# Layer 1 memory key/value fills regrouped, and per-layer ordering of the MLA steps with the output projection's first row units

A Trainium2 kernel in raw Bass, reviewed for correctness before it was run.

## The reference

~~~python
import math
import jax, jax.numpy as jnp
from jax import lax
import numpy as np
D_MODEL = 1024
BATCH = 1
SEQ = 256
DEPTH = 2
CHUNK = 64
N_MEM = 256
MEM_HEADS = 4
MEM_HEAD_DIM = D_MODEL // MEM_HEADS
D_MIX = D_MODEL
POOL_WINDOWS = (2, 4, 8, 16)
POOL_WIDTH = D_MIX // 4
POOL_GROUP = POOL_WIDTH // len(POOL_WINDOWS)
QK_NOPE = 128
QK_ROPE = 64
V_HEAD = 128
MLA_HEADS = (D_MIX - POOL_WIDTH) // V_HEAD
Q_LORA = 256
KV_LORA = 128
ROPE_BASE = 10000.0
D_FF = 2816
Q_BLOCK = 128
D_IN = POOL_WIDTH + Q_LORA + KV_LORA + QK_ROPE
ALPHA = (2 * DEPTH) ** 0.25
BETA = (8 * DEPTH) ** -0.25
LN_EPS = 1e-5
RMS_EPS = 1e-6
NEG_INF = -1e30
kernel_name = 'hybrid_pool_mla_macaron_deepnorm'
def layer_norm(x, g, b):
    xf = x.astype(jnp.float32)
    mu = jnp.mean(xf, axis=-1, keepdims=True)
    var = jnp.mean(jnp.square(xf - mu), axis=-1, keepdims=True)
    y = (xf - mu) * lax.rsqrt(var + LN_EPS) * g.astype(jnp.float32) + b.astype(jnp.float32)
    return y.astype(x.dtype)
def rms_norm(x, g):
    xf = x.astype(jnp.float32)
    y = xf * lax.rsqrt(jnp.mean(jnp.square(xf), axis=-1, keepdims=True) + RMS_EPS)
    return (y * g.astype(jnp.float32)).astype(x.dtype)
def swiglu(x, w13, w2):
    gate, up = jnp.split(x @ w13, 2, axis=-1)
    return (jax.nn.silu(gate) * up) @ w2
def rope(x, positions):
    half = QK_ROPE // 2
    inv_freq = ROPE_BASE ** (-jnp.arange(half, dtype=jnp.float32) / half)
    ang = positions.astype(jnp.float32)[..., None] * inv_freq
    ang = ang.reshape(ang.shape[:2] + (1,) * (x.ndim - 3) + (half,))
    cos, sin = jnp.cos(ang), jnp.sin(ang)
    xf = x.astype(jnp.float32)
    x1, x2 = xf[..., :half], xf[..., half:]
    out = jnp.concatenate([x1 * cos - x2 * sin, x2 * cos + x1 * sin], axis=-1)
    return out.astype(x.dtype)
def pool_mixer(u, pool_w, pool_scale):
    B, S, _ = u.shape
    uf = u.astype(jnp.float32)
    cs = jnp.cumsum(uf, axis=1)
    t = jnp.arange(S)
    means = []
    for g, w in enumerate(POOL_WINDOWS):
        csg = cs[..., g * POOL_GROUP:(g + 1) * POOL_GROUP]
        prev = jnp.pad(csg[:, :S - w], ((0, 0), (w, 0), (0, 0)))
        cnt = jnp.minimum(t + 1, w).astype(jnp.float32)[None, :, None]
        means.append((csg - prev) / cnt)
    d = (jnp.concatenate(means, axis=-1) - uf).astype(u.dtype)
    d = d.reshape(B, S, len(POOL_WINDOWS), POOL_GROUP)
    y = jnp.einsum('bsgc,gcd->bsgd', d, pool_w).reshape(B, S, POOL_WIDTH)
    return y * pool_scale
def mla_mixer(c_q, c_kv, k_pe, positions, q_norm_g, w_uq, kv_norm_g, w_ukv):
    B, S, _ = c_q.shape
    H = MLA_HEADS
    q = (rms_norm(c_q, q_norm_g) @ w_uq).reshape(B, S, H, QK_NOPE + QK_ROPE)
    q = jnp.concatenate([q[..., :QK_NOPE], rope(q[..., QK_NOPE:], positions)], axis=-1)
    kv = (rms_norm(c_kv, kv_norm_g) @ w_ukv).reshape(B, S, H, QK_NOPE + V_HEAD)
    k_nope, v = kv[..., :QK_NOPE], kv[..., QK_NOPE:]
    k_rot = rope(k_pe, positions)
    k = jnp.concatenate([k_nope, jnp.broadcast_to(k_rot[:, :, None, :], (B, S, H, QK_ROPE))], axis=-1)
    scale = (QK_NOPE + QK_ROPE) ** -0.5
    nb = S // Q_BLOCK
    q_blocks = q.reshape(B, nb, Q_BLOCK, H, QK_NOPE + QK_ROPE).transpose(1, 0, 2, 3, 4)
    q_idx = jnp.arange(S).reshape(nb, Q_BLOCK)
    k_chunk = jnp.arange(S) // CHUNK
    def attend(args):
        qb, qi = args
        s = jnp.einsum('bqhd,bkhd->bhqk', qb, k, preferred_element_type=jnp.float32) * scale
        mask = (qi[:, None] // CHUNK) >= k_chunk[None, :]
        s = jnp.where(mask[None, None], s, NEG_INF)
        p = jax.nn.softmax(s, axis=-1).astype(v.dtype)
        return jnp.einsum('bhqk,bkhd->bqhd', p, v)
    o = lax.map(attend, (q_blocks, q_idx))
    return o.transpose(1, 0, 2, 3, 4).reshape(B, S, H * V_HEAD)
def memory_cross_attention(x, mem, wq, wkv, wo):
    B, S, _ = x.shape
    q = (x @ wq).reshape(B, S, MEM_HEADS, MEM_HEAD_DIM)
    k, v = jnp.split(mem @ wkv, 2, axis=-1)
    k = k.reshape(B, mem.shape[1], MEM_HEADS, MEM_HEAD_DIM)
    v = v.reshape(B, mem.shape[1], MEM_HEADS, MEM_HEAD_DIM)
    s = jnp.einsum('bshd,bmhd->bhsm', q, k, preferred_element_type=jnp.float32) * MEM_HEAD_DIM ** -0.5
    p = jax.nn.softmax(s, axis=-1).astype(v.dtype)
    o = jnp.einsum('bhsm,bmhd->bshd', p, v).reshape(B, S, D_MODEL)
    return o @ wo
def setup_inputs(seed: int = 0) -> dict:
    key = jax.random.key(seed)
    ks = jax.random.split(key, 24)
    def nrm(k, shape, scale):
        return jax.random.normal(k, shape, jnp.float32) * scale
    x = nrm(ks[0], (BATCH, SEQ, D_MODEL), 1.0)
    mem = nrm(ks[1], (BATCH, N_MEM, D_MODEL), 1.0)
    start = jax.random.randint(ks[2], (BATCH, 1), 0, 8192, dtype=jnp.int32)
    positions = (start + jnp.arange(SEQ, dtype=jnp.int32)[None, :]).astype(jnp.int32)
    L = DEPTH
    return {
        'x': x,
        'mem': mem,
        'positions': positions,
        'ln_g': 1.0 + nrm(ks[3], (L, 4, D_MODEL), 0.05),
        'ln_b': nrm(ks[4], (L, 4, D_MODEL), 0.02),
        'ffn1_w13': nrm(ks[5], (L, D_MODEL, 2 * D_FF), D_MODEL ** -0.5),
        'ffn1_w2': nrm(ks[6], (L, D_FF, D_MODEL), BETA * D_FF ** -0.5),
        'w_in': nrm(ks[7], (L, D_MODEL, D_IN), D_MODEL ** -0.5),
        'pool_w': nrm(ks[8], (L, len(POOL_WINDOWS), POOL_GROUP, POOL_GROUP), POOL_GROUP ** -0.5),
        'pool_scale': 1.0 + nrm(ks[9], (L, POOL_WIDTH), 0.1),
        'q_norm_g': 1.0 + nrm(ks[10], (L, Q_LORA), 0.05),
        'w_uq': nrm(ks[11], (L, Q_LORA, MLA_HEADS * (QK_NOPE + QK_ROPE)), Q_LORA ** -0.5),
        'kv_norm_g': 1.0 + nrm(ks[12], (L, KV_LORA), 0.05),
        'w_ukv': nrm(ks[13], (L, KV_LORA, MLA_HEADS * (QK_NOPE + V_HEAD)), KV_LORA ** -0.5),
        'w_out': nrm(ks[14], (L, D_MIX, D_MODEL), BETA * D_MIX ** -0.5),
        'mem_wq': nrm(ks[15], (L, D_MODEL, D_MODEL), D_MODEL ** -0.5),
        'mem_wkv': nrm(ks[16], (L, D_MODEL, 2 * D_MODEL), D_MODEL ** -0.5),
        'mem_wo': nrm(ks[17], (L, D_MODEL, D_MODEL), BETA * D_MODEL ** -0.5),
        'ffn2_w13': nrm(ks[18], (L, D_MODEL, 2 * D_FF), D_MODEL ** -0.5),
        'ffn2_w2': nrm(ks[19], (L, D_FF, D_MODEL), BETA * D_FF ** -0.5),
    }
def reference(x, mem, positions, ln_g, ln_b, ffn1_w13, ffn1_w2, w_in, pool_w, pool_scale,
              q_norm_g, w_uq, kv_norm_g, w_ukv, w_out, mem_wq, mem_wkv, mem_wo,
              ffn2_w13, ffn2_w2):
    for l in range(DEPTH):
        x = layer_norm(ALPHA * x + 0.5 * swiglu(x, ffn1_w13[l], ffn1_w2[l]), ln_g[l, 0], ln_b[l, 0])
        h = x @ w_in[l]
        o0 = POOL_WIDTH
        o1 = o0 + Q_LORA
        o2 = o1 + KV_LORA
        u_pool, c_q, c_kv, k_pe = h[..., :o0], h[..., o0:o1], h[..., o1:o2], h[..., o2:]
        y_pool = pool_mixer(u_pool, pool_w[l], pool_scale[l])
        y_mla = mla_mixer(c_q, c_kv, k_pe, positions, q_norm_g[l], w_uq[l],
                          kv_norm_g[l], w_ukv[l])
        y_mix = jnp.concatenate([y_pool, y_mla], axis=-1) @ w_out[l]
        x = layer_norm(ALPHA * x + y_mix, ln_g[l, 1], ln_b[l, 1])
        y_mem = memory_cross_attention(x, mem, mem_wq[l], mem_wkv[l], mem_wo[l])
        x = layer_norm(ALPHA * x + y_mem, ln_g[l, 2], ln_b[l, 2])
        x = layer_norm(ALPHA * x + 0.5 * swiglu(x, ffn2_w13[l], ffn2_w2[l]), ln_g[l, 3], ln_b[l, 3])
    return x
_drawn_inputs = setup_inputs
def setup_inputs(seed=0):
    import zlib
    import numpy as np
    out = dict(_drawn_inputs(seed))
    spreads = {}
    factors = {'pool_scale': 2.667, 'q_norm_g': 8.0, 'kv_norm_g': 8.0}
    for name, (base, spread) in spreads.items():
        noise = np.random.default_rng([zlib.crc32(name.encode()), seed]).standard_normal(out[name].shape)
        drawn = base * np.exp(spread * noise) if base else spread * noise
        out[name] = __import__('jax').numpy.asarray(drawn.astype(out[name].dtype))
    for name, factor in factors.items():
        out[name] = (out[name] * factor).astype(out[name].dtype)
    return out
~~~

## The kernel before

This version passed the check below.

Parts that the change does not touch are left out, as marked.

~~~python
import math
from contextlib import ExitStack
import numpy as np
import concourse.bass as bass
from concourse import mybir
F32 = mybir.dt.float32
F32R = mybir.dt.float32r
I32 = mybir.dt.int32
ALU = mybir.AluOpType
ACT = mybir.ActivationFunctionType
AX = mybir.AxisListType
P = 128
POOL_WINDOWS = (2, 4, 8, 16)
CHUNK = 64
MEM_HEADS = 4
QK_NOPE, QK_ROPE, V_HEAD = 128, 64, 128
ROPE_BASE = 10000.0
LN_EPS, RMS_EPS, NEG_INF = 1e-5, 1e-6, -1e30
UNIT = 1024
RAW = 6
SLOTS = 6
HALVES = 2
BANKS = 4
BLOCK = 32
STEPS = 2
EARLY, PAD = 16, 8
C_ID, C_EARLY, C_WIDE, C_THIN, C_FREQ, C_HALF = 0, 128, 160, 162, 164, 196
C_ALL = 197
# ... lines 29 to 33 left out
ROUND = 1.5 * 2.0 ** 23
PI_IN = 3.1415925
# ... lines 36 to 47 left out
class Plan:
    def __init__(self):
        self.at, self.done, self.units_by = {}, {}, []
        self.n = dict(units=0, items=0)
    def section(self, name, marks):
        self.at[name] = dict(self.n)
        for mark in marks:
            for what in mark:
                if what == "U":
                    self.done["unit", self.n["units"]] = len(self.units_by) + 1
                    self.n["units"] += 1
                elif what == "I":
                    self.done["item", self.n["items"]] = len(self.units_by) + 1
                    self.n["items"] += 1
                else:
                    self.done[what] = len(self.units_by) + 1
            self.units_by.append(self.n["units"])
    def __getitem__(self, name):
        return self.at[name]
def trunk(nc, a, consts, out):
    L, D, F2 = a["ffn1_w13"].shape
    S = a["x"].shape[1]
    F = F2 // 2
    KT, TB, FT = D // P, S // P, F // P
    H = a["w_ukv"].shape[2] // (QK_NOPE + V_HEAD)
    Q_LORA, KV_LORA = a["w_uq"].shape[1], a["w_ukv"].shape[1]
    POOL_W = len(POOL_WINDOWS) * 64
    assert (S, D, FT, H, Q_LORA, KV_LORA) == (256, 1024, 22, 6, 256, 128)
    ALPHA = (2 * L) ** 0.25
    MLA_SCALE = (QK_NOPE + QK_ROPE) ** -0.5
    MEM_SCALE = (D // MEM_HEADS) ** -0.5
    PAIRS = H // 2
    SMALL = L * len(POOL_WINDOWS)
    ROW_W = Q_LORA + KV_LORA + QK_ROPE
    HALF = QK_ROPE // 2
    ROWS_TAIL, FFN_TAIL, TURN_IN_ROWS = 5, 4, 3
    FS = FT // 2
    LOOPS = (FS - 3) // STEPS
    LOOP_UNITS = 6 * STEPS
    LOOP_ITEMS = 2 * STEPS
    LOOP_MARKS = 6 * STEPS
    BLOCK_TURNED = FS - 1
    assert LOOPS * STEPS == FS - 3 and LOOP_UNITS % SLOTS == 0 and LOOP_UNITS % RAW == 0
    assert LOOP_ITEMS % BANKS == 0 and FFN_TAIL == 4
    FILL = {
        (0, "ln0"): [(0, 0)], (0, "rsqrt"): [(0, 4)], (0, "pt0"): [(0, 1)],
        (0, "pt1"): [(0, 2)], (0, "ln1"): [(0, 3)], (0, "soft"): [(0, 6)], (0, "pt"): [], (0, "ln2"): [(1, 0)],
        (0, "ln3"): [(1, 1)],
        (1, "ln0"): [(1, 2)], (1, "rsqrt"): [(1, 3)], (1, "pt0"): [(1, 4)],
        (1, "pt1"): [(1, 5)], (1, "ln1"): [(1, 6)], (1, "soft"): [(1, 7)], (1, "pt"): [], (1, "ln2"): [], (1, "ln3"): []}
    MLA_ORDER = [("score", 0), ("exp", 0), ("score", 1), ("exp", 1), ("scale", 0), ("scale", 1), ("fill", "pt0"),
                 ("pt", 0), ("score", 2), ("pv", 0), ("pt", 1), ("exp", 2), ("scale", 2), ("fill", "pt1"), ("pv", 1), ("pt", 2), ("rows", 0), ("pv", 2)]
    MEM_SCORES = [("score", 0), ("score", 1), ("scale", 0), ("scale", 1), ("fill", "soft")]
    MEM_ORDER = (MEM_SCORES + [("pt", 0), ("pt", 1), ("fill", "pt"), ("pt", 2), ("pt", 3)]
                 + [("pv", i) for i in range(MEM_HEADS)])
    assert L == 2 and not FILL[1, "pt"] and not FILL[1, "ln2"]
    WIDE = {(0, 4), (0, 6)}
    plan = Plan()
    UI, ITEM, UNIT_ = ["U", "I"], ["I"], ["U"]
    def plan_fill(l, place, inside=()):
        assert len(FILL[l, place]) == 1 or not inside
        for part in FILL[l, place]:
            if part in WIDE:
                plan.section(("kv", *part), [UNIT_, UNIT_, ITEM, UNIT_, UI])
                continue
            plan.section(("kv", *part), [UNIT_, *inside, UI])
            plan.n["items"] += freed_by_fill(l, place) - 1
    def first_turn_in_fill(e):
        return e % 4 in (0, 3)
    def freed_by_fill(l, place):
        return 2 if (l, place) in ((0, "ln2"), (0, "ln3")) else 1
    def turns_in_rows(e):
        return e % 4 == 2 and not FILL[e // 4, "ln2"]
    def plan_rows(name, e, begun=0):
        first = turned(4 + 2 * e) if turns_in_rows(e) else []
        plan.section(name, [UNIT_] * (KT - ROWS_TAIL - begun) + [[("y", e, 0)], [("half y", e)]]
                     + [UNIT_] * TURN_IN_ROWS + first + [UNIT_] * (ROWS_TAIL - 1 - TURN_IN_ROWS) + [["U", ("y", e, 1)]])
    def plan_turn(job):
        plan.section(("turn", job), turned(job))
    def turned(job):
        return [[("turned", job, c)] for c in range(HALVES)]
# ... lines 129 to 138 left out
    def plan_ffn(l, w):
        e = 4 * l + 3 * w
        assert plan.n["items"] % 2 == 0
        if e == 0:
            marks = [UNIT_] * 3 + [["U", "I", "I"]]
        else:
            marks = turned(second_turn(e)) + [ITEM] + [UNIT_] * 3 + [UI]
        for s in range(1, FS):
            marks += [UNIT_] * 2 + ([[("hidden", e, 0)]] if e == 0 and s == 1 else [])
            marks += [UNIT_, ["U", "I", "I"]] + [UNIT_] * (2 * (s < FS - 1))
        held = e == 4 * L - 1
        plan.section(("ffn", l, w), marks + [[("hidden", e, FS - 1)]] + [UNIT_] * (not held) + [[("y", e, 0)], [("half y", e)]]
                     + [UNIT_] * (2 + held) + [["U", ("y", e, 1)]])
    for l in range(L):
        plan_ffn(l, 0)
        plan_norm(4 * l, l, "ln0")
        plan.section(("win", l), turned(5 + 8 * l) + [ITEM] + [UNIT_] * 3 + [UI])
        plan.section(("winpool", l), [UNIT_])
        for b in range(TB):
            plan.section(("turned rows", l, b), [ITEM])
        plan.section(("winpool's rest", l), [UI])
        plan.section(("uqC", l), [ITEM, UI])
        plan_fill(l, "rsqrt")
        plan.section(("kn", l), [ITEM] * 2 + [UI])
        plan.section(("uqA", l), [ITEM, UI])
        plan.section(("turned q", l), [ITEM] * 2)
        plan.section(("uqB", l), [UI])
        plan.section(("v", l), [ITEM] * 3 + [UI])
        plan.section(("pool", l), [[("pool", l)]])
        for step, i in MLA_ORDER:
            if step == "fill":
                plan_fill(l, i)
            elif step == "rows":
                plan.section(("wout", l), [UNIT_] * 2)
            elif step not in ("exp", "scale"):
                plan.section((step, l, i), {"score": [[("score", l, i)]], "pt": [ITEM] * 2, "pv": [ITEM]}[step])
        plan_rows(("wout's rest", l), 4 * l + 1, 2)
        plan_norm(4 * l + 1, l, "ln1")
        plan.section(("wq", l), [UNIT_, UI] * (KT // 2))
        for step, i in MEM_ORDER:
            if step == "fill":
                plan_fill(l, i)
            elif step != "scale":
                plan.section(("m" + step, l, i), {"score": [[("mscore", l, i)]], "pt": [[("mpt", l, i)]], "pv": [ITEM]}[step])
        plan_rows(("wo", l), 4 * l + 2)
        plan_norm(4 * l + 2, l, "ln2")
        plan_ffn(l, 1)
        if l < L - 1:
            plan_norm(4 * l + 3, l, "ln3")
    done = plan.done
    UNITS = plan.n["units"]
    def first_of_stage(e):
        return plan[(("win", e // 4), ("wq", e // 4), ("ffn", e // 4, 1), ("ffn", e // 4 + 1, 0))[e % 4]]["units"]
    slot, last_user, free_after = [], [], []
    latest = [k - SLOTS for k in range(SLOTS)] + [-1] * 4
    last_ffn = plan["ffn", L - 1, 1]["units"]
    for n in range(UNITS):
        usable = list(range(SLOTS))
# ... lines 197 to 200 left out
        for l in range(L):
            if plan["v", l]["units"] <= n < plan["wout", l]["units"] + 4:
                usable.remove(4)
            if plan["win", l]["units"] + 5 <= n < plan["wout", l]["units"] + 5:
                usable.remove(5)
        k = min(usable, key=lambda k: latest[k])
        for l in range(L):
            if 4 <= k < SLOTS and latest[k] < plan["wout", l]["units"] <= n:
                after = done["item", plan["pv", l, PAIRS - 1]["items"]]
        slot.append(k)
        last_user.append(latest[k])
# ... lines 212 to 263 left out
    with ExitStack() as ctx:
        def sb(name, shape, dt=F32):
            return ctx.enter_context(nc.sbuf_tensor(name, shape, dt))
        def sem(name):
            return ctx.enter_context(nc.semaphore(name))
# ... lines 269 to 291 left out
        ps = ctx.enter_context(nc.psum_tensor("ps", [P, 8, 512], F32))
# ... lines 293 to 354 left out
        ROWSUM = [[st[:, 12 * b + c:12 * b + c + 1] for c in range(2)] for b in range(2)]
        SQUARES = [st[:, 12 * b + 2:12 * b + 3] for b in range(2)]
        NEGMEAN = [st[:, 12 * b + 3:12 * b + 4] for b in range(2)]
        centered = [tmp[:, b * D:(b + 1) * D] for b in range(2)]
        VEPS = [st[:, 30 + 4 * b:31 + 4 * b] for b in range(2)]
        RSTD = [st[:, 31 + 4 * b:32 + 4 * b] for b in range(2)]
        SUMSQ = [st[:, 84 + 2 * b:86 + 2 * b] for b in range(2)]
        MS, RMS = ([st[:, q + 2 * b:q + 2 + 2 * b] for b in range(2)] for q in (88, 92))
        MX, NEGM, SUM, REC = ([st[:, 36 + 12 * q + 4 * i:40 + 12 * q + 4 * i] for i in range(3)] for q in range(4))
# ... lines 364 to 462 left out
        def _(pe):
# ... lines 464 to 475 left out
            def take_bank(m, it=None):
                if m >= BANKS:
                    pe.wait_ge(bank_free, plus(m - BANKS + 1, it, LOOP_ITEMS))
            def unit_split(n, it=None):
                pe.wait_ge(lo_done, plus(n + 1, it, LOOP_UNITS))
# ... lines 481 to 502 left out
            def row_block(n, act, b, first, last_unit, halves=range(2), terms=range(3)):
# ... lines 504 to 508 left out
                return last
            def row_unit(n, act, first=False, it=None):
                unit_split(n, it)
                for b in range(TB):
# ... lines 513 to 538 left out
            def turn(job, src, b, e=None):
                for c in range(HALVES):
                    if e is not None:
                        pe.wait_ge(norm_done, normed(e, b, c))
                    turn_half(job, src, b, c)
            def fill(l, place, inside=None, between=None):
                for l, i in FILL[l, place]:
                    u, m = plan["kv", l, i]["units"], plan["kv", l, i]["items"]
# ... lines 547 to 592 left out
            def ffn(l, w):
# ... lines 594 to 685 left out
                def wait_hidden(s, it=None):
                    if by_blocks(e, s):
                        pe.wait_ge(hidden_lo, plus(blocks + s, it, STEPS))
                    else:
                        pe.wait_ge(bank_free, m + 2 * s + 2)
                def down(s, it=None):
                    wait_hidden(s, it)
# ... lines 693 to 727 left out
            def mix(l):
# ... lines 729 to 750 left out
                def turn_rows(b):
                    m = plan["turned rows", l, b]["items"]
                    take_bank(m)
                    pe.wait_ge(bank_free, at["win"]["items"] + b + 1)
                    for k in range(4):
                        last = nc.tensor.transpose(bank(m)[:, k * P:(k + 1) * P], row_of[b][:, k * P:(k + 1) * P], ident)
# ... lines 757 to 771 left out
                for b in range(TB):
                    pe.wait_ge(bank_free, plan["turned rows", l, b]["items"] + 1)
                    take_bank(m + b)
                    for k in range(2):
# ... lines 776 to 778 left out
                    reach(last, ("item", m + b), *([("unit", n)] if b else []))
                fill(l, "rsqrt")
                c_q = [cq[:, k] for k in range(2)]
                items_of("kn", 6, lambda i: [i * P], [cq[:, 2]])
# ... lines 783 to 786 left out
                    pe.wait_ge(rope_rows, TB * l + b + 1)
                    for k in range(3):
                        last = nc.tensor.transpose(bank(m + b)[:, k * P:(k + 1) * P], q_cos[b][:, k * P:(k + 1) * P],
                                                   ident)
                    reach(last, ("item", m + b))
                items_of("uqB", 2, lambda i: [(2 * k + i) * P for k in range(2)], c_q)
                n, m = at["v"]["units"], at["v"]["items"]
                unit_split(n)
                for i in range(4):
                    take_bank(m + i)
                    rows = slice((i // 2) * P, (i // 2 + 1) * P)
                    cols = (slice(0, 384), slice(384, 768), slice(0, 512), slice(512, 768))[i]
                    last = split_product(bank(m + i)[:, 0:cols.stop - cols.start], (cq[:, 2, 0, rows], cq[:, 2, 1, rows]),
                                         (slot_hi[slot[n]][:, cols], slot_lo[slot[n]][:, cols]), True, True)
                    reach(last, ("item", m + i), *([("unit", n)] if i == 3 else []))
                pe.wait_ge(pooled, l + 1)
                pe.wait_ge(small_landed, 16 * SMALL)
                for t in range(2):
                    last = nc.tensor.matmul(pool_bank[:, t, :], pw[:, l, t, :], poolM[:, t, :],
                                            start=t == 0, stop=True, skip_group_check=True)
                reach(last, ("pool", l))
                pe.wait_ge(bank_free, at["uqB"]["items"] + 1)
                for step, i in MLA_ORDER:
                    if step == "score":
                        mla_score(l, i)
                    elif step == "pt":
                        mla_turn(l, i)
                    elif step == "pv":
                        mla_values(l, i)
                    elif step == "fill":
                        fill(l, i)
                    elif step == "rows":
                        pe.wait_ge(pool_split, l + 1)
                        for r in range(2):
                            row_unit(plan["wout", l]["units"] + r, mixT[:, r], r == 0)
                n = plan["wout", l]["units"]
                def wait_values(r):
                    if r % 2 == 0:
                        pe.wait_ge(bank_free, plan["pv", l, (r - 2) // 2]["items"] + 1)
                for r in range(2, KT - ROWS_TAIL):
                    wait_values(r)
                    row_unit(n + r, mixT[:, r])
                tail = range(KT - ROWS_TAIL, KT)
                row_tail(4 * l + 1, [n + r for r in tail], [mixT[:, r] for r in tail], lambda i: wait_values(tail[i]))
            def mla_score(l, pr):
                if pr == 1:
                    pe.wait_ge(pool_split, l + 1)
                if pr == 2:
                    pe.wait_ge(exp_done, 5 * l + 1)
                s1, s0 = mla_scores(pr)
                q = qT[:, 6 + pr]
                for dst, tokens, keys in ((s1, slice(P, S), slice(0, S)), (s0, slice(0, P), slice(0, P))):
                    split_product(dst, (q[:, 0, tokens], q[:, 1, tokens]), (krT[:, :, 0, keys], krT[:, :, 1, keys]),
                                  True, False)
                    for e in range(2):
                        if dst is s0:
                            last = product(dst[:, e, :], q_first[pr // 2][:, (2 * pr + e) % 4, :], k_first[:, 2 * pr + e, :], False, True)
                            continue
                        q_, k = qT[:, 2 * pr + e], knT[:, 2 * pr + e]
                        split_product(dst[:, e, :], (q_[:, 0, tokens], q_[:, 1, tokens]),
                                      (k[:, 0, keys], k[:, 1, keys]), False, True)
                reach(last, ("score", l, pr))
            def mla_turn(l, pr):
                s1, s0 = mla_probs(pr)
                m = plan["pt", l, pr]["items"]
                pe.wait_ge(probs_ready, 5 * l + pr + 1)
                for e in range(2):
# ... lines 854 to 858 left out
            def mla_values(l, pr):
                pT = turned_probs[pr]
                m = plan["pv", l, pr]["items"]
                take_bank(m)
                for e in range(2):
                    pe.wait_ge(bank_free, plan["pt", l, pr]["items"] + e + 1)
                    cols = slice((2 * pr + e) * P, (2 * pr + e + 1) * P)
                    dst = two(bank(m))[:, e, :]
# ... lines 867 to 870 left out
            def memory(l):
# ... lines 872 to 874 left out
                for step, i in MEM_ORDER:
                    if step == "score":
                        for hh in range(MEM_HEADS):
                            if i == 0:
                                pe.wait_ge(bank_free, m + hh + 1)
                            for t in range(2):
                                q, k = qT[:, 2 * hh + t, :, i * P:(i + 1) * P], memK[:, 2 * hh + t]
# ... lines 882 to 894 left out
                    elif step == "pv":
                        m = plan["mpv", l, i]["items"]
                        take_bank(m)
                        wide = next((part for part in WIDE if part[0] == l and part[1] <= 4 + i < part[1] + 2), None)
                        pe.wait_ge(bank_free, plan["kv", *wide]["items"] + 2 if wide else plan["kv", l, 4 + i]["items"] + 1)
                        for ready, part, p_part in ((mem_probs_hi, 0, 0), (None, 1, 0), (mem_probs_lo, 0, 1)):
                            if ready is not None:
# ... lines 902 to 911 left out
                def wait_values(r):
                    if r % 2 == 0:
                        pe.wait_ge(bank_free, plan["mpv", l, r // 2]["items"] + 1)
                for r in range(KT - ROWS_TAIL):
                    wait_values(r)
                    row_unit(n + r, mixT[:, r], r == 0)
                tail = range(KT - ROWS_TAIL, KT)
                row_tail(4 * l + 2, [n + r for r in tail], [mixT[:, r] for r in tail], lambda i: wait_values(tail[i]))
            def warm(n):
                for _ in range(n):
# ... lines 922 to 936 left out
        def look_ahead(split, first):
            state = dict(next=first)
            def ahead_to(limit):
                while state["next"] < min(UNITS, limit):
                    split(state["next"])
                    state["next"] += 1
            def ahead(tag, more=0):
                limit = state["next"]
                while (limit < UNITS and last_user[limit] <= plan.units_by[done[tag] - 1] - 2 + more
# ... lines 946 to 957 left out
        def _(act):
# ... lines 959 to 962 left out
            def split_hi(n, it=None):
                act.wait_ge(raw_landed[n % RAW], plus(landed(n), it, 16 * len(source[n][1]) * LOOP_UNITS // RAW))
                if free_after[n]:
                    act.wait_ge(pe_done, plus(free_after[n], it, LOOP_MARKS))
# ... lines 967 to 974 left out
            def round_tiles(name, dst, eager=True, cols=slice(0, S)):
                m = plan[name]["items"]
                for i in range(dst.shape[1] // 2):
                    round_item(m + i, dst[:, 2 * i:2 * i + 2, 0, :], two(bank(m + i))[:, :, cols], eager=eager)
            def fill(l, place, eager=True):
                for l, i in FILL[l, place]:
                    m = plan["kv", l, i]["items"]
# ... lines 982 to 1044 left out
            def squares(e, b):
                act.wait_ge(mean_ready, 2 * e + b + 1)
                nc.scalar.activation(ps[:, 4 + 2 * b:6 + 2 * b, :].rearrange("p a s -> p (a s)"), x[:, b, :], ACT.Square,
                                     bias=NEGMEAN[b], scale=1.0, accum_out=SQUARES[b]).then_inc(squares_summed, 1)
            def norm(e, l=None, place=None):
                if turns_in_rows(e):
# ... lines 1051 to 1079 left out
            def mix(l):
# ... lines 1081 to 1091 left out
                for b in range(TB):
                    m = plan["turned rows", l, b]["items"]
                    act.wait_ge(pe_done, done["item", m])
                    tokens = slice(b * P, (b + 1) * P)
# ... lines 1096 to 1100 left out
                ahead_to(plan["uqC", l]["units"] + 3)
                m = plan["winpool's rest", l]["items"]
                act.wait_ge(pe_done, done["item", m])
                nc.scalar.copy(poolU[:, :, PAD:PAD + S], two(bank(m))).then_inc(pool_taken, 1)
                act.wait_ge(consts_landed, 16)
                for t in range(2):
                    last = nc.scalar.mul(poolW[:, t, :], two(bank(m))[:, t, :], cst[:, C_WIDE + t:C_WIDE + t + 1])
                last.then_inc(pool_taken, 1)
                ahead_to(plan["kn", l]["units"] + 1)
                ahead_to(plan["uqA", l]["units"] + 1)
                fill(l, "rsqrt", eager=False)
                ahead_to(plan["uqB", l]["units"] + 1)
                round_tiles(("kn", l), knT, eager=False)
                ahead_to(plan["v", l]["units"] + 1)
                round_tiles(("uqA", l), qT[:, 0:4, :, P:S], eager=False, cols=slice(P, S))
                for b in range(TB):
                    m = plan["turned q", l]["items"] + b
                    act.wait_ge(pe_done, done["item", m])
                    nc.scalar.copy(qT[:, 6:9, 0, b * P:(b + 1) * P], tiles(bank(m)[:, 0:384], 3)).then_inc(rope_hi, 1)
                round_tiles(("uqB", l), qT[:, 4:6, :, P:S], eager=False, cols=slice(P, S))
                m = plan["v", l]["items"]
                for i in range(2):
                    round_item(m + i, v[:, i // 2, 0, (i % 2) * 384:(i % 2 + 1) * 384], bank(m + i)[:, 0:384], eager=False)
                act.wait_ge(pe_done, done["pool", l])
                for t in range(2):
                    last = nc.scalar.mul(mixT[:, t, 0, :], pool_bank[:, t, :], pscale[:, l, t:t + 1])
                last.then_inc(pool_hi, 1)
                for step, pr in MLA_ORDER:
                    if step == "exp":
                        (s1, s0), (p1, p0) = mla_scores(pr), mla_probs(pr)
                        ahead(("score", l, pr))
                        exponentials(5 * l + pr, [(p[:, e, :], s[:, e, :], MLA_SCALE)
                                                  for p, s in ((p1, s1), (p0, s0)) for e in range(2)])
                    elif step == "pt":
                        m = plan["pt", l, pr]["items"]
                        for e in range(2):
                            round_item(m + e, turned_probs[pr][:, e, 0, 0:S], bank(m + e)[:, 0:S], eager=pr > 0)
                    elif step == "pv":
                        round_tiles(("pv", l, pr), mixT[:, 2 + 2 * pr:4 + 2 * pr])
                    elif step == "fill":
                        fill(l, pr, eager=pr != "pt0")
            def memory(l):
                round_tiles(("wq", l), qT[:, 0:8])
                for step, i in MEM_ORDER:
                    if step == "score":
                        ahead(("mscore", l, i))
                        exponentials(5 * l + PAIRS + i, [(mem_probs(i)[:, hh, :], mem_scores(i)[:, hh, :], MEM_SCALE)
                                                         for hh in range(MEM_HEADS)])
                    elif step == "pt":
                        ahead(("mpt", l, i))
                        act.wait_ge(pe_done, done["mpt", l, i])
                        nc.scalar.copy(mpT[:, 2 * i:2 * i + 2, 0, :], two(ps[:, 4 + i, :])).then_inc(mem_probs_hi, 1)
                    elif step == "pv":
                        round_tiles(("mpv", l, i), mixT[:, 2 * i:2 * i + 2])
                    elif step == "fill":
                        fill(l, i)
            def round_x(j):
                part = slice(2 * j, 2 * j + 2)
# ... lines 1159 to 1182 left out
        def _(dve):
# ... lines 1184 to 1201 left out
            def split_item(m, dst, src, hi, eager=True, freed=1, keep=None):
# ... lines 1203 to 1206 left out
                if keep is not None:
                    nc.vector.tensor_copy(*keep)
                nc.vector.tensor_tensor(dst, src, hi.bitcast(F32), ALU.subtract).then_inc(bank_free, freed)
            def split_query(m, t):
                split_item(m, qT[:, t:t + 2, 1, P:S], two(bank(m))[:, :, P:S], qT[:, t:t + 2, 0, P:S], eager=False,
                           keep=(q_first[t // 4][:, t % 4:t % 4 + 2, :], two(bank(m))[:, :, 0:P]))
            def split_tiles(name, dst, eager=True):
                m = plan[name]["items"]
                for i in range(dst.shape[1] // 2):
                    pair = dst[:, 2 * i:2 * i + 2]
                    split_item(m + i, pair[:, :, 1, :], two(bank(m + i)), pair[:, :, 0, :], eager=eager)
            def fill(l, place, eager=True):
                freed = freed_by_fill(l, place)
                for l, i in FILL[l, place]:
# ... lines 1221 to 1235 left out
            def ffn(l, w):
                m, f, e = plan["ffn", l, w]["items"], (2 * l + w) * FS, 4 * l + 3 * w
                def multiply(s, it=None):
# ... lines 1239 to 1241 left out
                    if by_blocks(e, s):
                        last.then_inc(bank_free, 2)
                    else:
                        last.then_inc(rows_ready, 1)
                def turn_blocks(s, i, it=None):
                    h = ev[:, (f + s) % 2, :].rearrange("p (b t c) -> p b t c", b=TB, t=2)
                    hT = hidden_T[:, :, :, :].rearrange("p t b s -> p b t s")
                    if i == 0:
                        dve.wait_ge(bank_free, plus(m + 2 * s + 2, it, LOOP_ITEMS))
                    tokens = slice(i * BLOCK, (i + 1) * BLOCK)
                    for j in range(0, P, BLOCK):
# ... lines 1253 to 1255 left out
                def split_hidden(s, it=None):
# ... lines 1257 to 1261 left out
                    else:
                        last.then_inc(bank_free, 2)
                u = plan["ffn", l, w]["units"]
                ahead_to(u + first_splits(e)) if first_splits(e) else ahead(("item", m + 1))
# ... lines 1266 to 1302 left out
            def norm(e, l=None, place=None):
# ... lines 1304 to 1391 left out
                else:
                    ahead_to(first + 4)
                    fill(l, place, eager=False)
                    turn(5 + 2 * e, xT, 1)
            def maxima(j, scores, masked, scale):
                for s in masked:
                    own(nc.vector.memset(s, NEG_INF))
# ... lines 1399 to 1402 left out
                settle()
                nc.vector.tensor_scalar(NEGM[j % 3], MX[j % 3], scale, -1.0, ALU.mult, ALU.mult).then_inc(max_ready, 1)
            def scale_probs(j, probs):
                dve.wait_ge(exp_done, j + 1)
# ... lines 1407 to 1415 left out
            def scale_rows(l, b):
# ... lines 1417 to 1430 left out
                for i, (lo, n) in enumerate(((0, Q_LORA), (Q_LORA, KV_LORA))):
                    last = nc.vector.scalar_tensor_tensor(
                        out=row_of[b][:, lo:lo + n], in0=bank(m)[:, lo:lo + n], scalar=RMS[b][:, i:i + 1],
                        in1=gains[:, lo:lo + n], op0=ALU.mult, op1=ALU.mult)
                last.then_inc(bank_free, 1)
            def turned_rows(l, b):
                m, tokens = plan["turned rows", l, b]["items"], slice(b * P, (b + 1) * P)
# ... lines 1438 to 1440 left out
                for e in range(2):
                    part = slice(e * QK_ROPE, (e + 1) * QK_ROPE)
                    last = nc.vector.tensor_tensor(krT[part, e, 1, tokens], bank(m)[part, 384:512],
                                                   krT[part, e, 0, tokens].bitcast(F32), ALU.subtract)
                last.then_inc(bank_free, 1)
            def rope_q(l, b):
                m = plan["uqC", l]["items"] + b
# ... lines 1448 to 1453 left out
                nc.vector.tensor_tensor(by_head(q_sin[b]), q, sinR[:, b, :].unsqueeze(1).broadcast_to([P, H, QK_ROPE]),
                                        ALU.mult).then_inc(bank_free, 2 - b)
                settle()
                dve.wait_ge(bank_free, m + 1)
                rope_sum(by_head(q_cos[b]), by_head(q_cos[b]), by_head(q_sin[b])).then_inc(rope_rows, 1)
            def mix(l):
# ... lines 1460 to 1470 left out
                ahead_to(plan["uqA", l]["units"] + 1)
                fill(l, "rsqrt", eager=False)
                ahead_to(plan["uqB", l]["units"] + 1)
                dve.wait_ge(rope_rows, TB * (l + 1))
# ... lines 1475 to 1482 left out
                    ahead_to(plan["v", l]["units"] + 1)
                for b in range(TB):
                    m, tokens = plan["turned q", l]["items"] + b, slice(b * P, (b + 1) * P)
                    dve.wait_ge(rope_hi, TB * l + b + 1)
                    nc.vector.tensor_tensor(qT[:, 6:9, 1, tokens], tiles(bank(m)[:, 0:384], 3),
                                            qT[:, 6:9, 0, tokens].bitcast(F32), ALU.subtract).then_inc(bank_free, 1)
                split_query(plan["uqB", l]["items"], 4)
                m = plan["v", l]["items"]
                for i in range(2):
                    hi, lo = (v[:, 0, c, i * 384:(i + 1) * 384] for c in range(2))
                    split_item(m + i, lo, bank(m + i)[:, 0:384], hi, eager=False)
                for i in range(2):
                    dve.wait_ge(pe_done, done["item", m + 2 + i])
                    nc.vector.tensor_copy(v_last[i], bank(m + 2 + i)[:, 0:512 - 256 * i]).then_inc(bank_free, 1)
                dve.wait_ge(pool_hi, l + 1)
                for t in range(2):
                    last = nc.vector.scalar_tensor_tensor(out=mixT[:, t, 1, :], in0=pool_bank[:, t, :],
                                                          scalar=pscale[:, l, t:t + 1],
                                                          in1=mixT[:, t, 0, :].bitcast(F32), op0=ALU.mult,
                                                          op1=ALU.subtract)
                last.then_inc(pool_split, 1)
                for step, pr in MLA_ORDER:
                    if step == "score":
                        s1, s0 = mla_scores(pr)
                        ahead(("score", l, pr))
                        dve.wait_ge(pe_done, done["score", l, pr])
                        maxima(5 * l + pr, [s1, s0], [s1[0:CHUNK, :, P + CHUNK:2 * P], s0[0:CHUNK, :, CHUNK:P]],
                               MLA_SCALE)
                    elif step == "scale":
                        p1, p0 = mla_probs(pr)
                        scale_probs(5 * l + pr, [p1[:, 0, :], p1[:, 1, :], p0[:, 0, :], p0[:, 1, :]])
                    elif step == "pt":
                        m, pT = plan["pt", l, pr]["items"], turned_probs[pr]
                        for e in range(2):
                            split_item(m + e, pT[:, e, 1, 0:S], bank(m + e)[:, 0:S], pT[:, e, 0, 0:S], eager=pr > 0,
                                       keep=(hidden_T[:, pr % 2, e, :], bank(m + e)[:, S:S + P]))
                    elif step == "pv":
                        split_tiles(("pv", l, pr), mixT[:, 2 + 2 * pr:4 + 2 * pr])
                    elif step == "fill":
                        fill(l, pr, eager=pr != "pt0")
            def memory(l):
                split_tiles(("wq", l), qT[:, 0:8])
                for step, i in MEM_ORDER:
                    if step == "score":
                        ahead(("mscore", l, i))
                        dve.wait_ge(pe_done, done["mscore", l, i])
                        maxima(5 * l + PAIRS + i, [mem_scores(i)], [], MEM_SCALE)
                    elif step == "scale":
                        scale_probs(5 * l + PAIRS + i, [mem_probs(i)[:, hh, :] for hh in range(MEM_HEADS)])
                    elif step == "pt":
                        pair = mpT[:, 2 * i:2 * i + 2]
                        dve.wait_ge(mem_probs_hi, MEM_HEADS * l + i + 1)
                        nc.vector.tensor_tensor(pair[:, :, 1, :], two(ps[:, 4 + i, :]), pair[:, :, 0, :].bitcast(F32),
                                                ALU.subtract).then_inc(mem_probs_lo, 1)
                    elif step == "pv":
                        split_tiles(("mpv", l, i), mixT[:, 2 * i:2 * i + 2])
                    elif i == "soft":
                        ahead_to(state["next"] + (2 if FILL[l, i][0] in WIDE else 1))
                        fill(l, i, eager=False)
                    elif step == "fill":
                        fill(l, i)
            def split_x(j):
# ... lines 1545 to 1567 left out
        def _(pool):
# ... lines 1569 to 1665 left out
            for l in range(L):
                for g in range(len(POOL_WINDOWS)):
                    rows = slice((g % 2) * 64, (g % 2 + 1) * 64)
                    pool.dma_start(pw[rows, l, g // 2, rows], a["pool_w"][l, g]).then_inc(small_landed, 16)
            pool.wait_ge(pscale_landed, 16 * 2 * L)
            for l in range(L):
                own(nc.gpsimd.tensor_tensor(pscale[:, l, :], pscale[:, l, :], cst[:, C_THIN:C_THIN + 2], ALU.mult))
            for l in range(L):
# ... lines 1674 to 1681 left out
                if l < L - 1:
                    load_row_gains(l + 1)
                pool.wait_ge(pe_done, done["score", l, PAIRS - 1])
                load_gains(4 * l + 1)
                for s in range(1, 4):
# ... lines 1687 to 1689 left out
_INS = ["x", "mem", "positions", "ln_g", "ln_b", "ffn1_w13", "ffn1_w2", "w_in", "pool_w", "pool_scale",
        "q_norm_g", "w_uq", "kv_norm_g", "w_ukv", "w_out", "mem_wq", "mem_wkv", "mem_wo", "ffn2_w13", "ffn2_w2"]
def kernel(**inputs):
# ... lines 1693 to 1699 left out
    aps = {n: nc.dram_tensor(n, v.shape, mybir.dt.from_np(v.dtype), kind="ExternalInput").ap()
           for n, v in arrays.items()}
    out = nc.dram_tensor("out_0", inputs["x"].shape, F32, kind="ExternalOutput").ap()
# ... lines 1703 to 1706 left out
~~~

## The change

In layer 1 the memory value parts 4 and 5 become one wide fill in the "rsqrt" gap, key part 3 moves to the "pt0" gap, and the "pt1" gap is left empty. The work for that empty gap comes from the output projection instead: `MLA_ORDER` becomes one list per layer. In layer 1 row units 0 and 1 run before the second value product and row unit 2 before the third, so TensorE stays busy while the softmax of the last pair is computed. `ROWS_BEGUN` tells the planner and the projection's remainder how many rows are already issued.

~~~diff
--- before.py
+++ after.py
@@ -92,17 +92,20 @@
     FILL = {
         (0, "ln0"): [(0, 0)], (0, "rsqrt"): [(0, 4)], (0, "pt0"): [(0, 1)],
         (0, "pt1"): [(0, 2)], (0, "ln1"): [(0, 3)], (0, "soft"): [(0, 6)], (0, "pt"): [], (0, "ln2"): [(1, 0)],
         (0, "ln3"): [(1, 1)],
-        (1, "ln0"): [(1, 2)], (1, "rsqrt"): [(1, 3)], (1, "pt0"): [(1, 4)],
-        (1, "pt1"): [(1, 5)], (1, "ln1"): [(1, 6)], (1, "soft"): [(1, 7)], (1, "pt"): [], (1, "ln2"): [], (1, "ln3"): []}
-    MLA_ORDER = [("score", 0), ("exp", 0), ("score", 1), ("exp", 1), ("scale", 0), ("scale", 1), ("fill", "pt0"),
-                 ("pt", 0), ("score", 2), ("pv", 0), ("pt", 1), ("exp", 2), ("scale", 2), ("fill", "pt1"), ("pv", 1), ("pt", 2), ("rows", 0), ("pv", 2)]
+        (1, "ln0"): [(1, 2)], (1, "rsqrt"): [(1, 4)], (1, "pt0"): [(1, 3)],
+        (1, "pt1"): [], (1, "ln1"): [(1, 6)], (1, "soft"): [(1, 7)], (1, "pt"): [], (1, "ln2"): [], (1, "ln3"): []}
+    MLA_BEGIN = [("score", 0), ("exp", 0), ("score", 1), ("exp", 1), ("scale", 0), ("scale", 1), ("fill", "pt0"),
+                 ("pt", 0), ("score", 2), ("pv", 0), ("pt", 1), ("exp", 2), ("scale", 2)]
+    MLA_ORDER = [MLA_BEGIN + [("fill", "pt1"), ("pv", 1), ("pt", 2), ("rows", (0, 1)), ("pv", 2)],
+                 MLA_BEGIN + [("rows", (0, 1)), ("pv", 1), ("pt", 2), ("rows", (2,)), ("pv", 2)]]
+    ROWS_BEGUN = [2, 3]
     MEM_SCORES = [("score", 0), ("score", 1), ("scale", 0), ("scale", 1), ("fill", "soft")]
     MEM_ORDER = (MEM_SCORES + [("pt", 0), ("pt", 1), ("fill", "pt"), ("pt", 2), ("pt", 3)]
                  + [("pv", i) for i in range(MEM_HEADS)])
     assert L == 2 and not FILL[1, "pt"] and not FILL[1, "ln2"]
-    WIDE = {(0, 4), (0, 6)}
+    WIDE = {(0, 4), (0, 6), (1, 4)}
     plan = Plan()
     UI, ITEM, UNIT_ = ["U", "I"], ["I"], ["U"]
     def plan_fill(l, place, inside=()):
         assert len(FILL[l, place]) == 1 or not inside
@@ -164,16 +167,16 @@
         plan.section(("turned q", l), [ITEM] * 2)
         plan.section(("uqB", l), [UI])
         plan.section(("v", l), [ITEM] * 3 + [UI])
         plan.section(("pool", l), [[("pool", l)]])
-        for step, i in MLA_ORDER:
+        for step, i in MLA_ORDER[l]:
             if step == "fill":
                 plan_fill(l, i)
             elif step == "rows":
-                plan.section(("wout", l), [UNIT_] * 2)
+                plan.section(("wout", l) if 0 in i else ("wout more", l), [UNIT_] * len(i))
             elif step not in ("exp", "scale"):
                 plan.section((step, l, i), {"score": [[("score", l, i)]], "pt": [ITEM] * 2, "pv": [ITEM]}[step])
-        plan_rows(("wout's rest", l), 4 * l + 1, 2)
+        plan_rows(("wout's rest", l), 4 * l + 1, ROWS_BEGUN[l])
         plan_norm(4 * l + 1, l, "ln1")
         plan.section(("wq", l), [UNIT_, UI] * (KT // 2))
         for step, i in MEM_ORDER:
             if step == "fill":
@@ -804,10 +807,14 @@
                 for t in range(2):
                     last = nc.tensor.matmul(pool_bank[:, t, :], pw[:, l, t, :], poolM[:, t, :],
                                             start=t == 0, stop=True, skip_group_check=True)
                 reach(last, ("pool", l))
+                n = plan["wout", l]["units"]
+                def wait_values(r):
+                    if r % 2 == 0:
+                        pe.wait_ge(bank_free, plan["pv", l, (r - 2) // 2]["items"] + 1)
                 pe.wait_ge(bank_free, at["uqB"]["items"] + 1)
-                for step, i in MLA_ORDER:
+                for step, i in MLA_ORDER[l]:
                     if step == "score":
                         mla_score(l, i)
                     elif step == "pt":
                         mla_turn(l, i)
@@ -816,15 +823,13 @@
                     elif step == "fill":
                         fill(l, i)
                     elif step == "rows":
                         pe.wait_ge(pool_split, l + 1)
-                        for r in range(2):
-                            row_unit(plan["wout", l]["units"] + r, mixT[:, r], r == 0)
-                n = plan["wout", l]["units"]
-                def wait_values(r):
-                    if r % 2 == 0:
-                        pe.wait_ge(bank_free, plan["pv", l, (r - 2) // 2]["items"] + 1)
-                for r in range(2, KT - ROWS_TAIL):
+                        for r in i:
+                            if r >= 2:
+                                wait_values(r)
+                            row_unit(n + r, mixT[:, r], r == 0)
+                for r in range(ROWS_BEGUN[l], KT - ROWS_TAIL):
                     wait_values(r)
                     row_unit(n + r, mixT[:, r])
                 tail = range(KT - ROWS_TAIL, KT)
                 row_tail(4 * l + 1, [n + r for r in tail], [mixT[:, r] for r in tail], lambda i: wait_values(tail[i]))
@@ -1124,9 +1129,9 @@
                 act.wait_ge(pe_done, done["pool", l])
                 for t in range(2):
                     last = nc.scalar.mul(mixT[:, t, 0, :], pool_bank[:, t, :], pscale[:, l, t:t + 1])
                 last.then_inc(pool_hi, 1)
-                for step, pr in MLA_ORDER:
+                for step, pr in MLA_ORDER[l]:
                     if step == "exp":
                         (s1, s0), (p1, p0) = mla_scores(pr), mla_probs(pr)
                         ahead(("score", l, pr))
                         exponentials(5 * l + pr, [(p[:, e, :], s[:, e, :], MLA_SCALE)
@@ -1500,9 +1505,9 @@
                                                           scalar=pscale[:, l, t:t + 1],
                                                           in1=mixT[:, t, 0, :].bitcast(F32), op0=ALU.mult,
                                                           op1=ALU.subtract)
                 last.then_inc(pool_split, 1)
-                for step, pr in MLA_ORDER:
+                for step, pr in MLA_ORDER[l]:
                     if step == "score":
                         s1, s0 = mla_scores(pr)
                         ahead(("score", l, pr))
                         dve.wait_ge(pe_done, done["score", l, pr])
~~~

## The check

The check is the build for the chip, then a run in the instruction-level simulator with its race detector on. The run must end, and the outputs must be finite and agree with the reference within bounds. The ways it can end:

A. it passes
B. a data race: two accesses to the same memory (SBUF, PSUM or DRAM) that nothing orders, a PSUM bank conflict among them
C. a semaphore race: a wait that different increments can meet, or an increment or clear that is not ordered with a wait and can change what the wait sees
D. deadlock or hang: instructions wait on each other for ever, whether the build finds the cycle, the simulator stops, or the run times out
E. NaN or inf turns up in an output or on the way
F. wrong values: finite, but they differ from the reference by more than the check allows
G. a read of memory that was never written or still holds another tile's data, or an access out of bounds
H. the build refuses the kernel: no space, an operand or instruction that the hardware rules do not allow, or a check of the builder such as low-precision accumulation
I. the chip stops the program with an error

## The review, before the run

**PSUM banks 4 to 7: the row accumulator against the scores of pair 2.** This place deserves the least trust.

- `ps` has 8 banks, and `BANKS = 4` gives banks 0 to 3 to the item ring.
- The row output is 256 x 1024 fp32. As two token blocks of 1024 columns it fills four 2 KiB banks, so it must take banks 4 to 7. `squares` agrees: it uses `ps[:, 4 + 2 * b:6 + 2 * b, :]`.
- The MLA scores cannot be in the item ring. Pair 1 waits for `pool_split` and pair 2 for `exp_done` at `5 * l + 1`. That is reuse of the pool bank and of pair 0's banks, all inside 4 to 7.
- `row_unit(n + r, mixT[:, r], r == 0)` with r = 0 therefore starts fresh accumulation over the banks that hold the scores.

In the old order, "rows" followed `("pt", 2)`. `mla_turn` for pair 2 waits `probs_ready >= 5 * l + 3`, which follows the scaling and so the exponentials of pair 2. That wait protected the score banks.

In the new layer 1 order, TensorE runs score 2, pv 0, pt 1, rows (0, 1). `("exp", 2)` and `("scale", 2)` stand before the rows in the list, but the TensorE loop has no branch for them. The waits that remain are:

- pt 1 waits `probs_ready >= 7`; pair 2 would be 8.
- The bank waits for pt 1 reach only the fill item and the first pt 0 item. VectorE frees both before it takes the maxima of score 2.
- "rows" waits `pool_split >= 2`, already met at score 1.
- `unit_split` waits for the low halves of the two row units. With V the unit of "v", these are V+3 and V+4.
  - Four slots are usable, so V+4 follows V in its slot.
  - At `ahead(("score", l, pr))` for pair 2, V+3 units are done, so the bound on `last_user` is V+1.
  - VectorE therefore splits both units before it waits for score 2. ScalarE has rounded both by its look-ahead at pv 0, ahead of its exp 2.

No wait implies `exp_done >= 8` or `max_ready` for pair 2. VectorE's maxima and its `memset(s, NEG_INF)` on these scores, then ScalarE's exponentials, are unordered with TensorE's matmuls into the same banks. ScalarE must still round pv 0 and pt 1 before exp 2, so the overlap is likely in time too. A `pe.wait_ge(exp_done, 5 * l + 3)` before the rows would close it. The Trainium skill's PSUM page says that the chip does not arbitrate two engines on one bank and quadrant: it raises a collision, and readers mostly get wrong data.

**Look-ahead against slots 4 and 5.** Unit wout+4 takes slot 4 and must wait for pv 2. At pv 1 the `last_user` test alone would now admit it, and VectorE would block before splitting pt 2. The `while` condition continues into lines not shown, and presumably tests `free_after`. This is a lesser risk of a hang.

**Counts.** The old layer 1 gaps held 2+2+2 units and 3 items; the new ones hold 4+2 units and 2+1 items. Totals and the parity assert in `plan_ffn` hold.

**Rows.** `wout` plans 2 units, "wout more" 1, and `plan_rows` starts with `begun` 3, so `KT - ROWS_TAIL - begun` is 0. `range(3, 3)` is empty and `n + 2` matches the third unit. Safe.

**Row 2 data.** `wait_values(2)` waits for the pv 0 item, which VectorE frees before pt 2. Safe.

**Wide part (1, 4).** The memory pv lookup through `WIDE` gives `items + 2` for heads 0 and 1, while heads 2 and 3 use parts 6 and 7. Layer 0 already runs a wide fill in this gap. Safe.

**Key part 3 at pt0.** Its item is freed before the wq items that the memory scores wait for. Safe.

**Numerics and shapes.** The arithmetic is unchanged. If the race went unreported, the exponentials of pair 2 would read partial projection sums.

Chances: A 4%, B 86%, C 1%, D 4%, E 1%, F 2%, G 1%, H 1%, I 0%.

Forecast: B.

## The result

The version failed with a data race.

~~~text
PsumBankConflict: PSUM bank conflict (core 0): PE WRITE(ps) and the earlier DVE WRITE(ps) both use PSUM bank 4, partitions 0-31, and nothing orders them: the earlier instruction is DVE instruction #1118 and engine PE is only synchronized with DVE instructions through #1115. Two engines may not access one 2048-byte PSUM bank within the same 32-partition quadrant at the same time, reads included and whether or not their bytes overlap (here partitions 0-63 on DVE and 0-127 on PE): the bank is one single-ported RAM per partition and the hardware does not arbitrate. On trn2 the NEFF runs to completion and NRT reports TRAINIUM_NC_ERROR_TYPE_PSUM_COLLISION (NRT_EXEC_COMPLETED_WITH_ERR, code 1004), a colliding read can return corrupted data and a colliding Activation or DVE write is mostly dropped; measured for every pairing of a PE write, an Activation read or write and a DVE read or write in one block, clean across quadrants and across banks. Order the two with a semaphore wait, or put them on different banks. (neuron-cc's scheduler fences such pairs, in a pass concourse does not run; Tile serializes the accesses to each PSUM bank.)
Prior Instruction I-8225 : DVE Memset wait:S[pe_done]>=364 out=[dt.float32@ps_set+2240:[[4096, 64], [256, 2], [1, 64]]] mode=Const constant=4048155338  update:S[dve_step]++1
Current Instruction I-4392 :  PE Matmult wait:S[lo_done]>=273 out=[dt.float32@ps_set+2048:[[4096, 128], [1, 512]]] in=[dt.float32r@w_hi_set:[[4096, 128], [1, 512]], dt.float32r@mixT_set:[[4096, 128], [1, 128]]] start_tensor_calc=True stop_tensor_calc=False tile_size=(128, 128) tile_position=(0, 0) 
~~~

## The repair

A later version passed the same check. Against the failing version:

~~~diff
--- before.py
+++ after.py
@@ -92,20 +92,19 @@
     FILL = {
         (0, "ln0"): [(0, 0)], (0, "rsqrt"): [(0, 4)], (0, "pt0"): [(0, 1)],
         (0, "pt1"): [(0, 2)], (0, "ln1"): [(0, 3)], (0, "soft"): [(0, 6)], (0, "pt"): [], (0, "ln2"): [(1, 0)],
         (0, "ln3"): [(1, 1)],
         (1, "ln0"): [(1, 2)], (1, "rsqrt"): [(1, 4)], (1, "pt0"): [(1, 3)],
         (1, "pt1"): [], (1, "ln1"): [(1, 6)], (1, "soft"): [(1, 7)], (1, "pt"): [], (1, "ln2"): [], (1, "ln3"): []}
     MLA_BEGIN = [("score", 0), ("exp", 0), ("score", 1), ("exp", 1), ("scale", 0), ("scale", 1), ("fill", "pt0"),
                  ("pt", 0), ("score", 2), ("pv", 0), ("pt", 1), ("exp", 2), ("scale", 2)]
     MLA_ORDER = [MLA_BEGIN + [("fill", "pt1"), ("pv", 1), ("pt", 2), ("rows", (0, 1)), ("pv", 2)],
-                 MLA_BEGIN + [("rows", (0, 1)), ("pv", 1), ("pt", 2), ("rows", (2,)), ("pv", 2)]]
-    ROWS_BEGUN = [2, 3]
+                 MLA_BEGIN + [("rows", (1,)), ("pv", 1), ("pt", 2), ("rows", (0,)), ("pv", 2)]]
     MEM_SCORES = [("score", 0), ("score", 1), ("scale", 0), ("scale", 1), ("fill", "soft")]
     MEM_ORDER = (MEM_SCORES + [("pt", 0), ("pt", 1), ("fill", "pt"), ("pt", 2), ("pt", 3)]
                  + [("pv", i) for i in range(MEM_HEADS)])
     assert L == 2 and not FILL[1, "pt"] and not FILL[1, "ln2"]
     WIDE = {(0, 4), (0, 6), (1, 4)}
     plan = Plan()
     UI, ITEM, UNIT_ = ["U", "I"], ["I"], ["U"]
     def plan_fill(l, place, inside=()):
         assert len(FILL[l, place]) == 1 or not inside
@@ -166,22 +165,23 @@
         plan.section(("uqA", l), [ITEM, UI])
         plan.section(("turned q", l), [ITEM] * 2)
         plan.section(("uqB", l), [UI])
         plan.section(("v", l), [ITEM] * 3 + [UI])
         plan.section(("pool", l), [[("pool", l)]])
         for step, i in MLA_ORDER[l]:
             if step == "fill":
                 plan_fill(l, i)
             elif step == "rows":
-                plan.section(("wout", l) if 0 in i else ("wout more", l), [UNIT_] * len(i))
+                if 0 in i:
+                    plan.section(("wout", l), [UNIT_] * 2)
             elif step not in ("exp", "scale"):
                 plan.section((step, l, i), {"score": [[("score", l, i)]], "pt": [ITEM] * 2, "pv": [ITEM]}[step])
-        plan_rows(("wout's rest", l), 4 * l + 1, ROWS_BEGUN[l])
+        plan_rows(("wout's rest", l), 4 * l + 1, 2)
         plan_norm(4 * l + 1, l, "ln1")
         plan.section(("wq", l), [UNIT_, UI] * (KT // 2))
         for step, i in MEM_ORDER:
             if step == "fill":
                 plan_fill(l, i)
             elif step != "scale":
                 plan.section(("m" + step, l, i), {"score": [[("mscore", l, i)]], "pt": [[("mpt", l, i)]], "pv": [ITEM]}[step])
         plan_rows(("wo", l), 4 * l + 2)
         plan_norm(4 * l + 2, l, "ln2")
@@ -802,39 +802,42 @@
                     last = split_product(bank(m + i)[:, 0:cols.stop - cols.start], (cq[:, 2, 0, rows], cq[:, 2, 1, rows]),
                                          (slot_hi[slot[n]][:, cols], slot_lo[slot[n]][:, cols]), True, True)
                     reach(last, ("item", m + i), *([("unit", n)] if i == 3 else []))
                 pe.wait_ge(pooled, l + 1)
                 pe.wait_ge(small_landed, 16 * SMALL)
                 for t in range(2):
                     last = nc.tensor.matmul(pool_bank[:, t, :], pw[:, l, t, :], poolM[:, t, :],
                                             start=t == 0, stop=True, skip_group_check=True)
                 reach(last, ("pool", l))
-                n = plan["wout", l]["units"]
-                def wait_values(r):
-                    if r % 2 == 0:
-                        pe.wait_ge(bank_free, plan["pv", l, (r - 2) // 2]["items"] + 1)
                 pe.wait_ge(bank_free, at["uqB"]["items"] + 1)
                 for step, i in MLA_ORDER[l]:
                     if step == "score":
                         mla_score(l, i)
                     elif step == "pt":
                         mla_turn(l, i)
                     elif step == "pv":
                         mla_values(l, i)
                     elif step == "fill":
                         fill(l, i)
                     elif step == "rows":
                         pe.wait_ge(pool_split, l + 1)
-                        for r in i:
-                            if r >= 2:
-                                wait_values(r)
-                            row_unit(n + r, mixT[:, r], r == 0)
-                for r in range(ROWS_BEGUN[l], KT - ROWS_TAIL):
+                        for r in range(2):
+                            n = plan["wout", l]["units"] + r
+                            unit_split(n)
+                            for b in i:
+                                last = row_block(n, mixT[:, r], b, r == 0, False)
+                            if 0 in i:
+                                reach(last, ("unit", n))
+                n = plan["wout", l]["units"]
+                def wait_values(r):
+                    if r % 2 == 0:
+                        pe.wait_ge(bank_free, plan["pv", l, (r - 2) // 2]["items"] + 1)
+                for r in range(2, KT - ROWS_TAIL):
                     wait_values(r)
                     row_unit(n + r, mixT[:, r])
                 tail = range(KT - ROWS_TAIL, KT)
                 row_tail(4 * l + 1, [n + r for r in tail], [mixT[:, r] for r in tail], lambda i: wait_values(tail[i]))
             def mla_score(l, pr):
                 if pr == 1:
                     pe.wait_ge(pool_split, l + 1)
                 if pr == 2:
                     pe.wait_ge(exp_done, 5 * l + 1)
~~~

## Which parts matter

Each of these was run through the same check:

- only the part of the repair at lines 175 to 178 (from `plan.section(("wout", l) if 0 in i else ("wout more", l), [UNIT_] * le`) of the failing version: was refused by the build ("AssertionError: (('unit', 274), 374, 373) /   line 935, in _: mix(l) /   line 831, in mix: row_unit(n + r, mixT[:, r], r == 0)")
- only the part of the repair at lines 811 to 814 (from `n = plan["wout", l]["units"]`) of the failing version: was refused by the build ("AssertionError: (('unit', 82), 104, 121) /   line 930, in _: mix(l) /   line 826, in mix: row_unit(n + r, mixT[:, r], r == 0)")
- only the part of the repair at lines 827 to 831 (from `for r in i:`) of the failing version: was refused by the build ("IndexError: slice (Some(256), Some(384), None) for dimension 2 is out of range [0, 256] for [128, 2, 256] /   line 465, in trunk: @block.tensor /   line 941, in _: mix(l)")
- the repair without its part at lines 101 to 102 (from `MLA_BEGIN + [("rows", (0, 1)), ("pv", 1), ("pt", 2), ("rows", (2,)), (`) of the failing version: was refused by the build ("IndexError: slice (Some(256), Some(384), None) for dimension 2 is out of range [0, 256] for [128, 2, 256] /   line 466, in trunk: @block.tensor /   line 938, in _: mix(l)")
- the repair without its part at lines 811 to 814 (from `n = plan["wout", l]["units"]`) of the failing version: passed the check

## Why

**The fault.** In layer 1, `MLA_ORDER` moved `("rows", (0, 1))` from after `("pt", 2)` to directly after `MLA_BEGIN`. The row products then write PSUM banks that still hold the scores of pair 2.

**The two instructions.**
- The matmul writes `ps_set+2048` with 4096 elements per partition and 512 per bank, so it writes bank 4. It waits `lo_done >= 273`, which is `unit_split(272)`. One partial run fails on `('unit', 274)` at the `row_unit` line inside "rows". The unit that run gets wrong is row 2, because its edit left row 2 out of that place in the plan. Row 0 is therefore unit 272, and this is its opening product (`start_tensor_calc=True`).
- The memset starts at 2240 = 2048 + 192, on 64 partitions, with two heads 256 apart. This is `s1[0:CHUNK, :, P + CHUNK:2 * P]`. It waits `pe_done >= 364`. The same partial run gives planned mark 374 and reached mark 373 for row 2. Its plan after score 2 is pv 0 (1 mark), pt 1 (2), rows (2), pv 1 (1), pt 2 (2), pv 2 (1), then row 2. So row 2 is ten marks after score 2, and 364 is the score of pair 2 in layer 1.

**Why nothing orders them.** TensorE runs score 2, pv 0, pt 1, rows. The entries `("exp", 2)` and `("scale", 2)` stand earlier in the list, but TensorE's loop has no branch for them.
- `mla_turn` for pair 1 waits `probs_ready >= 7`. Pair 2 would need 8.
- The `bank_free` waits of pv 0 and pt 1 reach at most the pt 0 items, which VectorE frees before it takes the maxima of pair 2.
- `pool_split >= 2` was already met at score 1.
- `lo_done >= 273` reaches only a weight split ahead of the memset. The message agrees: TensorE is synchronized through #1115 and the memset is #1118. Exactly which instruction #1115 is, the text does not show.

In the old order, `mla_turn` for pair 2 waited `probs_ready >= 5 * l + 3` before any row product. That wait, meant for the transposes, also protected the score banks.

The remaining maxima and ScalarE's exponentials of pair 2 lack an order in the same way. The message names a single pair; these were not reported.

**The repair.** It adds no new kind of wait. It splits the two early rows by token block: `("rows", (1,))` runs before pv 1 and `("rows", (0,))` after pt 2.
- `squares` writes `ps[:, 4 + 2 * b:6 + 2 * b, :]`, so block 0 is banks 4 and 5, and block 1 is banks 6 and 7. Block 0 now follows the wait `probs_ready >= 8`.
- Block 1 runs early on banks that pair 2 does not use, as the passing run implies. That their earlier users are the pool product and pair 1, covered by `pool_split` and by pt 1's wait, is inferred: the bank definitions are left out.

This is a real cure: the unordered access no longer exists.

**Which lines matter.** The new `MLA_ORDER` tuples and the `for b in i` loop with `row_block` belong together. Without the tuples, or with only the loop, block index 2 slices tokens 256 to 384 out of 256 and the build refuses.

The planner lines (`if 0 in i`, begun = 2) keep the marks in step with `reach`; alone they are refused too. They serve consistency and do not themselves remove the race. Deleting the early definitions of `n` and `wait_values` is not needed: the repair without that part passed. Setting `n` again after the loop belongs to the loop part, since the new loop rebinds `n`. The regrouped fills and the wide part `(1, 4)` stay in the passing version, so they are not the cause.

A `pe.wait_ge(exp_done, 5 * l + 3)` before the rows would probably also order it, at the price of stalling TensorE. Not run.

## On a chip

Yes, it can do harm: the Trainium skill's page "PSUM — Partial Sum Buffer" says that the hardware does not arbitrate two engines on one bank and quadrant, that it raises `PSUM_COLLISION` (status 1004), that colliding reads mostly return wrong data and that colliding VectorE or ScalarE writes are mostly dropped. By the code, a row product that lands before the exponentials of pair 2 would also replace their scores, even without a collision in the same cycle. How often the accesses would overlap in time on a chip is not shown.

## The review in hindsight

The review was right in letter, place and mechanism. The deciding step was to read the step list once per engine: "`("exp", 2)` and `("scale", 2)` stand before the rows in the list, but the TensorE loop has no branch for them." It then listed the remaining TensorE waits, those of pv 0 apart, with 7 against 8 for `probs_ready`, and named the memset `memset(s, NEG_INF)` against the row matmuls, which is the pair the tool reports. It also named the wait that had given protection in the old order.

Two limits are small. It counted the bank waits "for pt 1" only; pv 0 waits for both pt 0 items, which is one further but still ahead of the maxima, so the conclusion stands.

It also treated banks 4 to 7 as one region holding the scores. The repair shows that only block 0's half clashes with pair 2, so block 1's products could stay early without the wait that the review proposed. That wait was not run.

## What to carry to other kernels

When a step moves earlier in a list that several engines walk, go through the list as each engine sees it: an entry orders nothing on an engine that has no branch for it. Find which wait in the old order happened to protect the buffer, and check by number that a wait still in front of the moved step reaches the last reader and writer. For PSUM, do this by bank and quadrant, as the Trainium skill's PSUM page asks. Work out which banks each part of the step writes, since moving only the part whose banks' earlier users an existing wait already covers can keep the overlap without a new wait, as the repair appears to do here.
